# A change to a kernel

A Trainium2 kernel in raw Bass. Each change is traced through the code before it is run; then its result is given, and at the end why.

## The inputs

From the reference program:

~~~python
D_MODEL = 1024
BATCH = 1
SEQ = 256
DEPTH = 2
DEC_BATCH = 1
DEC_SEQ = 256
PAST_LEN = 128
CHUNK = 128
A_GROUPS = 8
A_WIDTH = D_MODEL
A_GROUP_DIM = A_WIDTH // A_GROUPS
B_HEADS = 8
B_HEAD_DIM = D_MODEL // (2 * B_HEADS)
B_WIDTH = B_HEADS * 2 * B_HEAD_DIM
Q_BLOCK = 128
ATTN_SCALE = B_HEAD_DIM ** -0.5
N_BUCKETS = 32
MAX_DIST = 128
D_FF = 2816
CONV_W = 3
EPS = 1e-6
SPLITS = (A_WIDTH, 2 * A_WIDTH, 2 * A_WIDTH + B_WIDTH, 2 * A_WIDTH + 2 * B_WIDTH,
          2 * A_WIDTH + 3 * B_WIDTH, 2 * A_WIDTH + 3 * B_WIDTH + D_MODEL)
IN_COLS = 2 * A_WIDTH + 3 * B_WIDTH + 2 * D_MODEL
kernel_name = "hybrid_sgu_diffattn_encoder"
_drawn_inputs = setup_inputs
def setup_inputs(seed: int = 0) -> dict:
    key = jax.random.key(seed)
    ks = jax.random.split(key, 20)
    f32 = jnp.float32
    nrm = lambda k, shape, scale: jax.random.normal(k, shape, f32) * scale
    return {
        "x_prompt": nrm(ks[0], (BATCH, SEQ, D_MODEL), 1.0),
        "x_sample": nrm(ks[1], (DEC_BATCH, DEC_SEQ, D_MODEL), 1.0),
        "rel_bias": nrm(ks[2], (N_BUCKETS, B_HEADS), 0.5),
        "g_mix": 1.0 + nrm(ks[3], (DEPTH, D_MODEL), 0.02),
        "w_in": nrm(ks[4], (DEPTH, D_MODEL, IN_COLS), D_MODEL ** -0.5),
        "sgu_g": 1.0 + nrm(ks[5], (DEPTH, A_WIDTH), 0.02),
        "sgu_w": nrm(ks[6], (DEPTH, A_GROUPS, CHUNK, CHUNK), 0.5 * CHUNK ** -0.5),
        "sgu_b": 1.0 + nrm(ks[7], (DEPTH, A_GROUPS, CHUNK), 0.1),
        "lam_qk": nrm(ks[8], (DEPTH, 4, B_HEAD_DIM), 0.1),
        "sub_g": 1.0 + nrm(ks[9], (DEPTH, 2 * B_HEAD_DIM), 0.02),
        "w_br": nrm(ks[10], (DEPTH, 2, A_WIDTH, D_MODEL), A_WIDTH ** -0.5),
        "w_out": nrm(ks[11], (DEPTH, D_MODEL, D_MODEL), D_MODEL ** -0.5),
        "g_ffn": 1.0 + nrm(ks[12], (DEPTH, D_MODEL), 0.02),
        "w_up": nrm(ks[13], (DEPTH, D_MODEL, 2 * D_FF), D_MODEL ** -0.5),
        "conv_w": nrm(ks[14], (DEPTH, CONV_W, 2 * D_FF), CONV_W ** -0.5),
        "conv_b": nrm(ks[15], (DEPTH, 2 * D_FF), 0.02),
        "w_down": nrm(ks[16], (DEPTH, D_FF, D_MODEL), D_FF ** -0.5),
        "g_final": 1.0 + nrm(ks[17], (D_MODEL,), 0.02),
    }
def setup_inputs(seed=0):
    import zlib
    import numpy as np
    out = dict(_drawn_inputs(seed))
    spreads = {}
    factors = {'sgu_g': 8.0, 'sub_g': 5.281, 'g_ffn': 3.088, 'conv_b': 2.908, 'g_final': 2.869}
    for name, (base, spread) in spreads.items():
        noise = np.random.default_rng([zlib.crc32(name.encode()), seed]).standard_normal(out[name].shape)
        drawn = base * np.exp(spread * noise) if base else spread * noise
        out[name] = __import__('jax').numpy.asarray(drawn.astype(out[name].dtype))
    for name, factor in factors.items():
        out[name] = (out[name] * factor).astype(out[name].dtype)
    return out
~~~

## The kernel

This version passes the check below. Parts that the changes do not touch are left out, as marked.

~~~python
import math
import numpy as np
import concourse.bass as bass
from concourse import mybir
F32 = mybir.dt.float32
F32R = mybir.dt.float32r
ALU = mybir.AluOpType
ACT = mybir.ActivationFunctionType
AX = mybir.AxisListType
LN_EXP = "natural_log_exp_and_others"
P = 128
D_MODEL = 1024
KT = D_MODEL // P
SEQ = 256
REQS = 2
N = REQS * SEQ
TOK = N // P
DEPTH = 2
HEADS = 8
GROUPS = 8
D_FF = 2816
FT = D_FF // P
CONV_W = 3
EPS = 1e-6
N_BUCKETS = 32
MAX_DIST = 128
ATTN_SCALE = 64 ** -0.5
CW = 256
PAIRS = D_MODEL // CW
# ... lines 30 to 38 left out
S_D = S_F + 2 * FSLOT
SLOTS = S_D + 3 * PAIRS
HALVES = 2 * SLOTS
EVACS = 2 * S_D + 2 * PAIRS
UNITS = 4 * HEADS
assert SLOTS % 2 == 0
def kd(s):
    s %= SLOTS
    return KD_BESIDE if 4 <= s < S_M1 else KD_FIRST if s < 4 else KD_REST
# ... lines 48 to 51 left out
C_FIRST = C_FFN + KT
C_SUB = C_FIRST + KT
C_ONE = C_SUB + 1
C_LAM = C_ONE + 1
C_SUBS = C_LAM + 1
NPAR = C_SUBS + 1
ROWS2 = C_ONE - P
def lam_init(layer):
    return 0.8 - 0.6 * math.exp(-0.3 * layer)
def bucket_onehot():
    f = np.float32
    half = N_BUCKETS // 2
# ... lines 64 to 70 left out
def encoder_kernel(nc, x_prompt, x_sample, rel_bias, g_mix, w_in, sgu_g, sgu_w, sgu_b, lam_qk, sub_g,
                   w_br, w_out, g_ffn, w_up, conv_w, conv_b, w_down, g_final, y_prompt, y_sample):
    onehot = nc.inline_tensor(bucket_onehot(), "bucket_onehot")
    x_spill = nc.dram_tensor("x_spill", [P, KT, N], F32, kind="Internal")
    bias_rows = nc.dram_tensor("bias_rows", [HEADS, 2 * SEQ], F32, kind="Internal")
# ... lines 76 to 79 left out
    raw = [sb(f"raw{i}", 8 * i, [P, 8, CW]) for i in range(2)]
    w_hi = [sb(f"w_hi{i}", 16 + 8 * i, [P, 8, CW], F32R) for i in range(2)]
    w_lo = [sb(f"w_lo{i}", 32 + 8 * i, [P, 8, CW], F32R) for i in range(2)]
    xg_hi = sb("xg_hi", 48, [P, KT, N], F32R)
    xg_lo = sb("xg_lo", 64, [P, KT, N], F32R)
# ... lines 85 to 91 left out
    par_all = small("par_all", [P, DEPTH, NPAR])
    par = small("par", [P, NPAR])
    ident = small("ident", [P, P])
# ... lines 95 to 105 left out
    lam_s = small("lam_s", [P, DEPTH, 2])
    lam_e = small("lam_e", [P, DEPTH, 2])
# ... lines 108 to 118 left out
    x_res = sb("x_res", 135, [P, KT, N])
# ... lines 120 to 148 left out
    par_rows = sb("par_rows", 151, [P, DEPTH, 2, P])
    lam_in = sb("lam_in", 153, [P, DEPTH, 4, 64])
    lam_pr = sb("lam_pr", 155, [P, DEPTH, 2, 64])
    buckets = sb("buckets", 157, [N_BUCKETS, 2 * SEQ - 1])
    table = sb("table", 159, [N_BUCKETS, HEADS])
    bias_v = sb("bias_v", 187, [HEADS, 2 * SEQ])
    gain_fin = sb("gain_fin", 199, [P, D_MODEL])
    y_tok = sb("y_tok", 151, [P, TOK, D_MODEL])
    bank = [nc.alloc_psum_tensor(f"bank{i}", [P, 512], F32) for i in range(8)]
    LOGIT, TRANS, HEAD = 4, 6, 7
    HEAD_SUM = LOGIT
    def f32(ap):
        return ap.bitcast(F32)
# ... lines 162 to 164 left out
    raw_in = [sem(f"raw_in{i}") for i in range(2)]
    hi_split = sem("hi_split")
    lo_vector = sem("lo_vector")
    lo_pool = sem("lo_pool")
    proj_done = sem("proj_done")
    evacuated = sem("evacuated")
    xg_hi_ok, xg_lo_ok = sem("xg_hi_ok"), sem("xg_lo_ok")
# ... lines 172 to 176 left out
    par_ok = sem("par_ok")
# ... lines 178 to 195 left out
    x_in = [sem(f"x_in{t}") for t in range(TOK)]
    x_kept = sem("x_kept")
    lam_in_ok, table_in, bias_out = sem("lam_in_ok"), sem("table_in"), sem("bias_out")
    par_in = [sem(f"par_in{i}") for i in range(DEPTH)]
    setup_t, setup_c, par_t = sem("setup_t"), sem("setup_c"), sem("par_t")
    lam_pr_ok, lam_s_ok, lam_e_ok, lam_ok = sem("lam_pr_ok"), sem("lam_s_ok"), sem("lam_e_ok"), sem("lam_ok")
    gain_in, y_t, y_tok_ok, y_out = sem("gain_in"), sem("y_t"), sem("y_tok_ok"), sem("y_out")
    y_ok = [sem(f"y_ok{i}") for i in range(2)]
    Y_ORDER = range(TOK)
# ... lines 205 to 222 stand in the diff
    def _(sp):
        for t in range(TOK):
            src = (x_prompt, x_sample)[t // 2]
            sp.dma_start(x_tok[:, t, :], src[0, (t % 2) * P:(t % 2 + 1) * P, :]).then_inc(x_in[t], 16)
        for l in range(DEPTH):
            def load(s, src, off=0, n=8):
                sp.wait_ge(lo_vector, l * SLOTS + off + (s + 1))
                sp.wait_ge(lo_pool, l * SLOTS + off + (s + 1))
                sp.dma_start(raw[s % 2][:, 0:n, :], src).then_inc(raw_in[s % 2], 16)
            def block_of(w, col, kt=(0, 8)):
                v = w[bass.ds(l, 1)].rearrange("a (t p) c -> p (a t) c", p=P)
                return v[:, kt[0]:kt[0] + kt[1], bass.ds(col, CW)]
            br = w_br.rearrange("l b k c -> l (b k) c")
# ... lines 236 to 245 stand in the diff
                        sp.wait_ge(sguw_t, l * 2 + 2)
                        sp.wait_ge(bias_out, 16)
                        toeplitz = bass.AP(bias_rows, 0, [[1, P], [2 * SEQ, HEADS], [1, 3 * P]])
                        sp.dma_start(bias_t[:, :, :], toeplitz).then_inc(bias_in, 16)
            for j in range(0, PAIRS // 2):
                for n in range(2):
                    load(S_U + n, block_of(w_in, (2 * j + n) * CW + COL_U), off=2 * j)
            load(S_M1, block_of(w_in, COL_GB))
            load(S_M1 + 1, block_of(br, 0, (KT, KT)))
            gain_row = sgu_g[bass.ds(l, 1)].rearrange("a d -> (a d)").partition_broadcast(P)
            sbias_row = sgu_b[bass.ds(l, 1)].rearrange("a g t -> (a g t)").partition_broadcast(P)
            sp.wait_ge(qk_done, l * UNITS + UNITS)
            sp.dma_start(gain_b[:, :], gain_row)\
              .then_inc(sgu_in, 16)
            sp.dma_start(sbias_b[:, :, :].rearrange("p g t -> p (g t)"), sbias_row)\
# ... lines 261 to 267 left out
            sp.wait_ge(ya_lo_ok, l * 8 + 8)
            sp.dma_start(x_res[:, :, :], x_spill.ap()).then_inc(reloaded, 16)
# ... lines 270 to 279 left out
        sp.wait_ge(lo_vector, DEPTH * SLOTS + 1)
        sp.wait_ge(lo_pool, DEPTH * SLOTS + 1)
        sp.dma_start(raw[0][:, :, :], w_in[0, :, 0:CW].rearrange("(t p) c -> p t c", p=P)).then_inc(raw_in[0], 16)
        sp.wait_ge(g_lo_ok, DEPTH * FT)
        sp.dma_start(gain_fin[:, :], g_final.partition_broadcast(P)).then_inc(gain_in, 16)
        sp.wait_ge(spilled, 16 * DEPTH)
        for n, t in enumerate(Y_ORDER):
            sp.wait_ge(y_ok[n % 2], n // 2 + 1)
            y = (y_prompt, y_sample)[t // 2]
            sp.dma_start(y[0, (t % 2) * P:(t % 2 + 1) * P, :], y_tok[:, t, :]).then_inc(y_out, 16)
        sp.wait_ge(y_out, 16 * TOK)
    @block.gpsimd
    def _(pool):
        nc.gpsimd.memset(ident[:, :], 0.0).then_inc(ident_ok, 1)
# ... lines 294 to 296 left out
        nc.gpsimd.memset(junk[:, :], 0.0).then_inc(lo_pool, 2)
# ... lines 298 to 310 left out
        for l in range(DEPTH):
# ... lines 312 to 316 left out
            def k_parts(p, half):
                t, hi, lo = qk_f32[half], k_hi[(2 * p + half) % 3], k_lo[(2 * p + half) % 3]
                pool.wait_ge(qk_hi_ok, l * 16 + 4 * p + (half + 3))
                for m in range(2):
                    rows = slice(64 * m, 64 * m + 64)
# ... lines 322 to 356 left out
    def _(sc):
        def norm_operands(norm, m, ready, scale):
            sc.wait_ge(evacuated, ready)
            nc.scalar.activation(xg_hi[:, m, :], x_res[:, m, :], ACT.Identity, scale=scale).then_inc(xg_hi_ok, 1)
# ... lines 361 to 364 left out
            nc.scalar.activation(sq[m % 2][:, :], x_res[:, m, :], ACT.Square).then_inc(sq_ok, 1)
        def split_slot(l, s, off=0, n=8, free=True):
            sc.wait_ge(raw_in[s % 2], (l * SLOTS + off) * 8 + 16 * (s // 2 + 1))
            if free:
                sc.wait_ge(proj_done, proj_n(l, s - 2, 1, 2 * off))
            nc.scalar.activation(w_hi[s % 2][:, 0:kd(s), :], raw[s % 2][:, 0:kd(s), :], ACT.Copy).then_inc(hi_split, 1)
            nc.scalar.activation(w_hi[s % 2][:, kd(s):n, :], raw[s % 2][:, kd(s):n, :], ACT.Copy).then_inc(hi_split, 1)
        def norm_rms(norm):
            sc.wait_ge(ss_done, norm + 1)
            nc.scalar.activation(ln_buf[:, :], bank[HEAD][:, :], ACT.Ln, scale=1.0 / D_MODEL, bias=eps[:, :])\
# ... lines 375 to 416 stand in the diff
                split_slot(l, s, off, n, free)
            def qk_hi(p, o):
                h, t = 2 * p + o % 2, qk_f32[o % 2]
                sc.wait_ge(evacuated, evac_n(l, slot_evac(S_R + 4 * p + o // 2, o % 2)))
                if h >= 3:
                    sc.wait_ge(qk_done, l * UNITS + 4 * (h - 2))
                if (p, o) == (0, 3):
                    sc.wait_ge(spilled, l * 16 + 16)
                for m in range(2):
                    rows, other = slice(64 * m, 64 * m + 64), slice(64 - 64 * m, 128 - 64 * m)
                    dst = (q_st if o < 2 else k_hi)[h % 3]
                    last = nc.scalar.activation(dst[rows, m, :], t[rows, :], ACT.Copy)
                    if o >= 2:
                        last = nc.scalar.activation(dst[other, m, :], t[rows, :], ACT.Copy)
                last.then_inc(qk_hi_ok, 1)
            def exps(r, i):
                a = 8 * r + i
                sc.wait_ge(max_ok, l * UNITS + a + 1)
                for m in range(2):
                    nc.scalar.activation(logit[i % 2][:, m, :], logit[i % 2][:, m, :], ACT.Exp,
# ... lines 437 to 446 left out
            def head_out(h):
                if h:
                    sc.wait_ge(yb_lo_ok, l * HEADS + h)
                sc.wait_ge(pv_done, l * 16 + 2 * h + 2)
                nc.scalar.activation(head_o[:, :], bank[HEAD][:, :], ACT.Copy).then_inc(head_o_ok, 1)
                sc.wait_ge(head_o_ok, l * HEADS + h + 1)
                nc.scalar.activation(head_sq[:, :], head_o[:, :], ACT.Square).then_inc(head_sq_ok, 1)
            def head_norm(h):
                sc.wait_ge(head_ss, l * HEADS + h + 1)
                nc.scalar.activation(head_rms[:, :], bank[HEAD_SUM][:, :], ACT.Ln, scale=1.0 / P, bias=eps[:, :])\
                  .then_inc(head_ln_ok, 1)
                sc.wait_ge(head_ln_ok, l * HEADS + h + 1)
                nc.scalar.activation(head_rms[:, :], head_rms[:, :], ACT.Exp, scale=-0.5).then_inc(head_rms_ok, 1)
            def head_hi(h):
                sc.wait_ge(head_y_ok, l * HEADS + h + 1)
                nc.scalar.activation(yb_hi[:, h, :], head_o[:, :], ACT.Copy).then_inc(yb_hi_ok, 1)
            def va_squares(p, half):
                sc.wait_ge(evacuated, evac_n(l, slot_evac(S_R + 4 * p + 3, half)))
# ... lines 465 to 470 left out
            def attention_window(r, i):
# ... lines 472 to 484 left out
                    exps(r, i + 1)
                elif r + 1 < PAIRS:
                    exps(r + 1, 0)
                if i == 6:
                    head_out(2 * r)
            for i in range(8):
                if i % 2 == 0:
# ... lines 492 to 497 stand in the diff
                    for b in range(2):
                        sc.wait_ge(sguw_t, l * 2 + b + 1)
                        nc.scalar.activation(sgu_t[:, 4 * b:4 * b + 4, :],
                                             bank[LOGIT + b][:, :].rearrange("p (g t) -> p g t", g=4), ACT.Copy)\
                          .then_inc(sguw_ok, 1)
                if i == 7:
                    va_squares(0, 0)
# ... lines 505 to 525 left out
            def sigmoid(s, off, half):
                sc.wait_ge(evacuated, evac_n(l, slot_evac(s, half)) + 2 * off)
                nc.scalar.activation(gate[half][:, :], gate[half][:, :], ACT.Sigmoid).then_inc(gate_ok, 1)
            def gating_hi(j, half):
                sc.wait_ge(mix_y_ok, l * 8 + j * 2 + (half + 1))
                nc.scalar.activation(ya_hi[:, bass.ds(2 * j + half, 1), :].rearrange("p a n -> p (a n)"),
                                     mix[half][:, :], ACT.Copy).then_inc(ya_hi_ok, 1)
# ... lines 533 to 590 left out
            def gated_hi(i, half):
                sc.wait_ge(gated_ok, (l * FSLOT + i) * 2 + (half + 1))
                nc.scalar.activation(g_hi[:, bass.ds(2 * i + half, 1), :].rearrange("p a n -> p (a n)")
                                     if not isinstance(i, int) else g_hi[:, 2 * i + half, :],
                                     gated[half][:, :], ACT.Copy).then_inc(g_hi_ok, 1)
# ... lines 596 to 599 left out
            for j in range(PAIRS):
# ... lines 601 to 603 left out
                for half in range(2):
                    m = 2 * j + half
                    norm_operands(2 * l + 2, m, evac_n(l, down_evac(j, half)), par[:, C_NEXT + m:C_NEXT + m + 1])
        sc.wait_ge(ss_done, 2 * DEPTH + 1)
        nc.scalar.activation(ln_buf[:, 0:TOK], bank[HEAD][:, :].rearrange("p (t q) -> p t q", t=TOK)[:, :, 0], ACT.Ln,
                             scale=1.0 / D_MODEL, bias=eps[:, :]).then_inc(log_ok, 1)
        sc.wait_ge(log_ok, 2 * DEPTH + 1)
        nc.scalar.activation(rms_col[:, :], ln_buf[:, 0:TOK], ACT.Exp, scale=-0.5).then_inc(rms_ok, 1)
        sc.wait_ge(rms_ok, 2 * DEPTH + 1)
        sc.wait_ge(y_tok_ok, KT)
        for t in Y_ORDER[1::2]:
            nc.scalar.activation(y_tok[:, t, :], y_tok[:, t, :], ACT.Copy, scale=rms_col[:, t:t + 1]).then_inc(y_ok[1], 1)
    @block.vector
    def _(ve):
        nc.vector.memset(ones[:, :], 1.0).then_inc(consts, 1)
        nc.vector.memset(eps[:, :], EPS).then_inc(consts, 1)
        nc.vector.memset(par_all[:, :, C_ONE:C_ONE + 1], 1.0).then_inc(lo_vector, 2)
        def take_parameters(l):
# ... lines 622 to 628 stand in the diff
            ve.wait_ge(evacuated, ready)
            ve.wait_ge(xg_hi_ok, norm * KT + (m + 1))
# ... lines 631 to 685 stand in the diff
                nc.vector.tensor_tensor(w_lo[p_][:, 0:kd(s), :], raw[p_][:, 0:kd(s), :], f32(w_hi[p_][:, 0:kd(s), :]),
                                        ALU.subtract).then_inc(lo_vector, 1)
            def qk_lo(p, o):
                h, t = 2 * p + o % 2, qk_f32[o % 2]
                hi, lo = ((q_st, q_st) if o < 2 else (k_hi, k_lo))
                ve.wait_ge(qk_hi_ok, l * 16 + 4 * p + (o + 1))
                for m in range(2):
                    rows, other = slice(64 * m, 64 * m + 64), slice(64 - 64 * m, 128 - 64 * m)
                    last = nc.vector.tensor_tensor(lo[h % 3][other, m, :], t[rows, :], f32(hi[h % 3][rows, m, :]),
                                                   ALU.subtract)
                last.then_inc(qk_lo_vector, 1)
            def per_token(ap, t, n):
                return rms_col[:, t:t + 2].unsqueeze(2).to_broadcast([P, 2, n])
            def evac_round(p, n, half):
                s = S_R + 4 * p + n
                b = bank[2 * (s % 2) + half]
                ve.wait_ge(proj_done, proj_n(l, s, half))
                if n < 2:
# ... lines 704 to 709 left out
                    nc.vector.tensor_tensor(qk_f32[half][:, :], b[:, :], rms[:, :], ALU.mult).then_inc(evacuated, 1)
                else:
# ... lines 712 to 718 left out
                    nc.vector.tensor_tensor(dst, b[:, :].rearrange("p (t c) -> p t c", t=2),
                                            per_token(rms_col, t, CW), ALU.mult).then_inc(evacuated, 1)
            def softmax_in(r, i):
# ... lines 722 to 726 left out
                last = 3 * P - 1 - (P - qt * P)
                rel = bias_t[:, head:head + 1, last:last - SEQ if last >= SEQ else None:-1].to_broadcast([P, 2, SEQ])
                nc.vector.scalar_tensor_tensor(
                    logit[i % 2][:, :, :], bank[LOGIT + i % 2][:, :].rearrange("p (m k) -> p m k", m=2),
                    ATTN_SCALE, rel, ALU.mult, ALU.add).then_inc(biased, 1)
# ... lines 732 to 734 left out
            def softmax_out(r, i):
# ... lines 736 to 739 left out
                nc.vector.tensor_tensor(map_wt[i % 2][:, :], map_wt[i % 2][:, :], par[:, C_ONE:C_LAM + 1], ALU.mult)\
# ... lines 741 to 744 left out
                nc.vector.tensor_scalar(attn[i % 2][:, :], logit[i % 2][:, 1, :], map_wt[i % 2][:, 1:2], None,
                                        ALU.mult).then_inc(map1_ok, 1)
                ve.wait_ge(map1_ok, l * UNITS + a + 1)
                nc.vector.scalar_tensor_tensor(attn[i % 2][:, :], logit[i % 2][:, 0, :], map_wt[i % 2][:, 0:1],
                                               attn[i % 2][:, :], ALU.mult, ALU.add).then_inc(attn_ok, 1)
            def head_y_(h):
                if h:
                    ve.wait_ge(yb_lo_ok, l * HEADS + h)
                ve.wait_ge(head_rms_ok, l * HEADS + h + 1)
                nc.vector.scalar_tensor_tensor(head_o[:, :], head_o[:, :], par[:, C_SUBS:C_SUBS + 1],
                                               head_rms[:, :], ALU.mult, ALU.mult).then_inc(head_y_ok, 1)
            def head_lo(h):
# ... lines 757 to 763 stand in the diff
                if 1 <= i <= 4:
                    qk_lo(0, i - 1)
                evac_round(0, i // 2, i % 2)
                if i == 2:
# ... lines 768 to 773 stand in the diff
                for i in range(8):
                    if i % 2 == 0:
                        split(4 * (r + 1) + i // 2 + 1)
                    softmax_out(r, i)
                    if i + 1 < 8:
                        softmax_in(r, i + 1)
                    elif r + 1 < PAIRS:
# ... lines 781 to 793 left out
                    else:
                        s, half = S_U + i // 2, i % 2
                        ve.wait_ge(proj_done, proj_n(l, s, half))
                        nc.vector.tensor_tensor(u_t[:, i, :], bank[2 * (s % 2) + half][:, :], rms[:, :], ALU.mult)\
                          .then_inc(evacuated, 1)
                    if r == PAIRS - 1 and i == 3:
                        ve.wait_ge(va_sq_ok, l * 16 + 16)
                        nc.vector.tensor_reduce(va_rms[:, :], va_sq[:, :, :], AX.X, ALU.add).then_inc(va_sum_ok, 1)
            head_y_(HEADS - 2)
            head_lo(HEADS - 2)
            def spatial_gating(j, last_head=False):
# ... lines 805 to 808 left out
                for t in range(TOK):
                    nc.vector.scalar_tensor_tensor(
                        va_n[:, t, :], va[:, bass.ds(j, 1), t, :].rearrange("p a c -> p (a c)"), va_rms[:, t:t + 1],
                        gain_b[:, bass.ds(j * CW, CW)], ALU.mult, ALU.mult).then_inc(va_n_ok, 1)
                split(S_M1 + 1, off=2 * j)
                for half in range(2):
                    ve.wait_ge(evacuated, evac_n(l, slot_evac(S_M1 - 1, half)) + 4 * j)
                    ve.wait_ge(proj_done, proj_n(l, S_M1, half, 4 * j))
                    nc.vector.tensor_tensor(gate[half][:, :], bank[half][:, :], rms[:, :], ALU.mult)\
                      .then_inc(evacuated, 1)
# ... lines 819 to 931 left out
            for j in range(PAIRS):
# ... lines 933 to 935 left out
                for half in range(2):
                    m = 2 * j + half
                    ve.wait_ge(proj_done, proj_n(l, S_D + 3 * j + 2, half))
                    nc.vector.tensor_tensor(x_res[:, m, :], bank[2 * (j % 2) + half][:, :], x_res[:, m, :], ALU.add)\
                      .then_inc(evacuated, 1)
                    split_x(2 * l + 2, m, evac_n(l, down_evac(j, half)), par[:, C_NEXT + m:C_NEXT + m + 1])
        ve.wait_ge(gain_in, 16)
        for m in range(KT):
            ve.wait_ge(y_t, m + 1)
            nc.vector.tensor_tensor(y_tok[:, :, m * P:(m + 1) * P],
                                    bank[Y_BANKS[m % 5]][:, :].rearrange("p (t c) -> p t c", t=TOK),
                                    gain_fin[:, m * P:(m + 1) * P].unsqueeze(1).to_broadcast([P, TOK, P]),
                                    ALU.mult).then_inc(y_tok_ok, 1)
        ve.wait_ge(y_tok_ok, KT)
        ve.wait_ge(rms_ok, 2 * DEPTH + 1)
        for t in Y_ORDER[0::2]:
            nc.vector.tensor_scalar(y_tok[:, t, :], y_tok[:, t, :], rms_col[:, t:t + 1], None, ALU.mult)\
              .then_inc(y_ok[0], 1)
    @block.tensor
    def _(pe):
        pe.wait_ge(ident_ok, 2)
        pe.wait_ge(consts, 2)
        def turn_parameters(l):
# ... lines 959 to 989 stand in the diff
            def split_ready_rest(s, off=0):
                pe.wait_ge(lo_pool, l * SLOTS + off + (s + 3))
            def product(out, s, half, x_hi, x_lo, kt, k0=0, first=True, last=True, before_k=None, k_pool=None):
                cols, w = slice(half * P, (half + 1) * P), s % 2
                for k in range(kt):
                    if k == kd(s) and k_pool is not None:
                        k_pool()
                    if before_k is not None:
                        before_k(k)
                    a = k0 + k
                    nc.tensor.matmul(out, w_hi[w][:, k, cols], x_hi[:, a, :], start=first and k == 0, stop=False)
                    nc.tensor.matmul(out, w_hi[w][:, k, cols], x_lo[:, a, :], start=False, stop=False)
                    mm = nc.tensor.matmul(out, w_lo[w][:, k, cols], x_hi[:, a, :], start=False,
                                          stop=last and k == kt - 1)
                return mm
# ... lines 1005 to 1012 stand in the diff
                    split_ready(s, off)
                bank_free(s, half, off)
                product(bank[2 * w + half][:, :], s, half, x_hi, x_lo, KT, before_k=before_k,
                        k_pool=(lambda: split_ready_rest(s, off)) if half == 0 else None).then_inc(proj_done, 1)
            def token_half(s, half):
                w = s % 2
                if half == 0:
                    split_ready(s)
                bank_free(s, half)
                for a in range(2):
                    t = slice((2 * half + a) * P, (2 * half + a + 1) * P)
                    out = bank[2 * w + half][:, a * CW:(a + 1) * CW]
                    for k in range(KT):
                        if k == kd(s) and half == 0 and a == 0:
                            split_ready_rest(s)
                        nc.tensor.matmul(out, xg_hi[:, k, t], w_hi[w][:, k, :], start=k == 0, stop=False)
                        nc.tensor.matmul(out, xg_lo[:, k, t], w_hi[w][:, k, :], start=False, stop=False)
                        mm = nc.tensor.matmul(out, xg_hi[:, k, t], w_lo[w][:, k, :], start=False, stop=k == KT - 1)
                mm.then_inc(proj_done, 1)
# ... lines 1032 to 1034 left out
            def logits(r, i):
# ... lines 1036 to 1044 left out
                if a >= 10 and a % 4 == 2:
                    pe.wait_ge(head_ln_ok, l * HEADS + (a - 6) // 4)
                q0 = req * SEQ + qt * P
                for m in range(2):
                    for k_part in (k_hi, k_lo):
                        mm = nc.tensor.matmul(bank[LOGIT + i % 2][:, m * SEQ:(m + 1) * SEQ], q_st[h][:, m, q0:q0 + P],
                                              k_part[h][:, m, req * SEQ:(req + 1) * SEQ],
                                              start=k_part is k_hi, stop=k_part is k_lo)
                mm.then_inc(qk_done, 1)
            def turn(r, i):
# ... lines 1055 to 1058 left out
                for kt in range(2):
                    mm = nc.tensor.transpose(bank[TRANS][:, kt * P:(kt + 1) * P], attn[i % 2][:, kt * P:(kt + 1) * P],
                                             ident[:, :])
                mm.then_inc(trans_done, 1)
            def values(r, j):
                hh, req, st, n = j // 2, j % 2, r % 2, 4 * r + j
                pe.wait_ge(attn_t_ok, l * UNITS + 2 * n + 2)
                if j == 0:
                    pe.wait_ge(evacuated, evac_n(l, slot_evac(S_R + 4 * r + 2, 1)))
                if req == 0 and n:
                    pe.wait_ge(head_o_ok, l * HEADS + n // 2)
                for kt in range(2):
                    mm = nc.tensor.matmul(bank[HEAD][:, req * SEQ:(req + 1) * SEQ],
                                          v_tok[st][:, 2 * req + kt, hh * P:(hh + 1) * P], attn_t[j % 2][:, kt, :],
                                          start=kt == 0, stop=kt == 1)
                mm.then_inc(pv_done, 1)
            def head_sum(h):
                pe.wait_ge(head_sq_ok, l * HEADS + h + 1)
                pe.wait_ge(biased, l * UNITS + min(4 * h + 9, UNITS))
                nc.tensor.matmul(bank[HEAD_SUM][:, :], ones[:, :], head_sq[:, :], start=True, stop=True).then_inc(head_ss, 1)
            def x_ready(norm):
# ... lines 1080 to 1100 stand in the diff
                            if g % 4 == 3:
                                mm.then_inc(sguw_t, 1)
            pe.wait_ge(rms_col_ok, l + 1)
            logits(0, 0)
            logits(0, 1)
            for r in range(PAIRS):
                for i in range(8):
                    n, half = i // 2, i % 2
                    s = S_R + 4 * (r + 1) + n
                    if n < 2 or r == PAIRS - 1:
                        feature_half(s, half, xg_hi, xg_lo)
# ... lines 1112 to 1115 left out
                    elif r:
# ... lines 1117 to 1129 left out
            def mixing(j):
                pe.wait_ge(va_n_ok, l * 16 + 4 * j + 4)
                if isinstance(j, int):
                    pe.wait_ge(head_ln_ok, l * HEADS + HEADS)
                for half in range(2):
                    for n in range(TOK):
                        mm = nc.tensor.matmul(bank[LOGIT + half][:, n * P:(n + 1) * P], va_n[:, n, half * P:(half + 1) * P],
                                              sgu_t[:, bass.ds(2 * j + half, 1), :].rearrange("p a t -> p (a t)"),
                                              start=True, stop=True)
                    mm.then_inc(mixed, 1)
# ... lines 1140 to 1145 left out
            feature_half(S_M1 + 1, 0, yb_hi, yb_lo,
                         before_k=lambda k: pe.wait_ge(yb_lo_ok, l * HEADS + (k + 1)))
# ... lines 1148 to 1173 left out
            with pe.Fori(1, FSLOT) as i:
                for n in range(2):
                    for half in range(2):
                        feature_half(S_F + n, half, xg_hi, xg_lo, 2 * i)
            with pe.Fori(0, PAIRS // 2) as jj:
                for jn in range(2):
                    for c, (k0, n) in enumerate(DCH):
                        s = S_D + 3 * jn + c
                        split_ready(s, 6 * jj)
                        for half in range(2):
                            if c == 0:
                                if jn == 0:
                                    pe.wait_ge(evacuated, evac_n(l, slot_evac(S_D - 2, half)) + jj * 4)
                                else:
                                    pe.wait_ge(evacuated, evac_n(l, slot_evac(S_D - 1, half)) + jj * 4)
                            if half == 0:
                                pe.wait_ge(g_lo_ok, l * FT + (k0 + n))
                            product(bank[2 * jn + half][:, :], s, half, g_hi, g_lo, n, k0, first=c == 0, last=c == 2,
                                    k_pool=(lambda: split_ready_rest(s, 6 * jj)) if half == 0 else None)\
                                .then_inc(proj_done, 1)
        for m in range(KT):
            if m == 6:
                pe.wait_ge(sum_ok, (2 * DEPTH + 1) * (KT - 1))
                for t in range(TOK):
# ... lines 1198 to 1204 stand in the diff
                mm = nc.tensor.transpose(bank[Y_BANKS[m % 5]][:, t * P:(t + 1) * P], x_res[:, m, t * P:(t + 1) * P],
                                         ident[:, :])
            mm.then_inc(y_t, 1)
    block.__exit__(None, None, None)
_INS = ["x_prompt", "x_sample", "rel_bias", "g_mix", "w_in", "sgu_g", "sgu_w", "sgu_b", "lam_qk", "sub_g",
        "w_br", "w_out", "g_ffn", "w_up", "conv_w", "conv_b", "w_down", "g_final"]
_OUTS = [((1, SEQ, D_MODEL), "float32"), ((1, SEQ, D_MODEL), "float32")]
# ... lines 1212 to 1225 left out
~~~

## The check

Each version is built for the chip and then run in the instruction-level simulator with its race detector on. The run must end, and the outputs must be finite and agree with the reference within bounds. A version can fail by a data race, a semaphore race, a deadlock, NaN or inf, wrong values, a read of memory that it has not written, or a refusal by the build. The simulator fills memory that was never written with NaN and refuses most reads of bytes that still belong to an earlier tile.

## Change 1, to the kernel above

~~~diff
--- before.py
+++ after.py
@@ -205,18 +205,34 @@
     Y_BANKS = (4, 5, 6, 0, 1)
     PAR_LOADS = 7
     X_BANK = (2, 3, 4, 5, 6, 7, 2, 3)
-    KEPT_LATE = (5, 4, 3, 2)
-    SETUP_EVACS = KT
+    KEPT = (0, 1, 6, 7, 5, 4, 3, 2)
     def evac_n(l, e):
-        return l * EVACS + (SETUP_EVACS + e + 1)
+        return l * EVACS + (e + 1)
     def slot_evac(s, half):
         return 2 * s + half
     def down_evac(pair, half):
         return 2 * S_D + 2 * pair + half
     def proj_n(l, s, half, off=0):
         return l * HALVES + off + (2 * s + half + 1)
+    def par_bank(l):
+        return bank[TRANS if l else 0]
     def units(i):
         return i // 4, (i // 2) % 2, i % 2
+    def load_parameters(queue, l):
+        cw = conv_w[l].rearrange("j (t p) -> (j t) p", p=P)
+        nxt = g_mix[l + 1] if l + 1 < DEPTH else g_final
+        rows = [(cw, CONV_W * 2 * FT), (conv_b[l].rearrange("(t p) -> t p", p=P), 2 * FT),
+                (nxt.rearrange("(t p) -> t p", p=P), KT), (g_ffn[l].rearrange("(t p) -> t p", p=P), KT),
+                (g_mix[l].rearrange("(t p) -> t p", p=P), KT), (sub_g[l:l + 1, :], 1)]
+        at = 0
+        for src, n in rows:
+            done = 0
+            while done < n:
+                k = min(n - done, P - (at + done) % P)
+                b, r = divmod(at + done, P)
+                queue.dma_start(par_rows[r:r + k, l, b, :], src[done:done + k, :]).then_inc(par_in[l], 16)
+                done += k
+            at += n
     block = nc.Block()
     block.__enter__()
     @block.sync
@@ -236,10 +252,21 @@
             mixing_w = sgu_w[bass.ds(l, 1)].rearrange("a g t s -> t (a g) s")
             for p in range(PAIRS):
                 for n, col in enumerate((COL_Q, COL_K, COL_VB, COL_VA)):
+                    if (l, p, n) == (0, 0, 1):
+                        sp.wait_ge(raw_in[0], 16)
                     load(S_R + 4 * p + n, block_of(w_in, col + CW * p))
+                    if (l, p, n) == (0, 0, 1):
+                        for layer in range(1, DEPTH):
+                            load_parameters(sp, layer)
+                        sp.dma_start(buckets[:, :], onehot.ap()).then_inc(table_in, 16)
+                        sp.dma_start(table[:, :], rel_bias).then_inc(table_in, 16)
+                        for layer in range(DEPTH):
+                            sp.dma_start(lam_in[:, layer, :, :].rearrange("p a d -> p (a d)"),
+                                         lam_qk[layer].rearrange("a d -> (a d)").partition_broadcast(P))\
+                              .then_inc(lam_in_ok, 16)
                     if (p, n) == (0, 2):
                         sp.wait_ge(xg_lo_ok, l * 16 + 8)
-                        sp.wait_ge(x_kept, len(KEPT_LATE))
+                        sp.wait_ge(x_kept, KT)
                         sp.dma_start(x_spill.ap(), x_res[:, :, :]).then_inc(spilled, 16)
                         sp.dma_start(sgu_raw[:, :, :], mixing_w).then_inc(sguw_in, 16)
                     if (p, n) == (1, 0):
@@ -375,42 +402,24 @@
               .then_inc(log_ok, 1)
             sc.wait_ge(log_ok, norm + 1)
             nc.scalar.activation(rms[:, :], ln_buf[:, :], ACT.Exp, scale=-0.5).then_inc(rms_ok, 1)
-        for l in range(DEPTH):
-            cw = conv_w[l].rearrange("j (t p) -> (j t) p", p=P)
-            nxt = g_mix[l + 1] if l + 1 < DEPTH else g_final
-            rows = [(cw, CONV_W * 2 * FT), (conv_b[l].rearrange("(t p) -> t p", p=P), 2 * FT),
-                    (nxt.rearrange("(t p) -> t p", p=P), KT), (g_ffn[l].rearrange("(t p) -> t p", p=P), KT),
-                    (g_mix[l].rearrange("(t p) -> t p", p=P), KT), (sub_g[l:l + 1, :], 1)]
-            at = 0
-            for src, n in rows:
-                done = 0
-                while done < n:
-                    k = min(n - done, P - (at + done) % P)
-                    b, r = divmod(at + done, P)
-                    nc.scalar.dma_start(par_rows[r:r + k, l, b, :], src[done:done + k, :]).then_inc(par_in[l], 16)
-                    done += k
-                at += n
-            nc.scalar.dma_start(lam_in[:, l, :, :].rearrange("p a d -> p (a d)"),
-                         lam_qk[l].rearrange("a d -> (a d)").partition_broadcast(P)).then_inc(lam_in_ok, 16)
-        nc.scalar.dma_start(buckets[:, :], onehot.ap()).then_inc(table_in, 16)
-        nc.scalar.dma_start(table[:, :], rel_bias).then_inc(table_in, 16)
+        load_parameters(nc.scalar, 0)
+        nc.scalar.preload_act_table_set(LN_EXP)
         sc.wait_ge(consts, 2)
         sc.wait_ge(setup_c, 2)
         for m in range(KT):
-            sc.wait_ge(setup_t, m + 1 if m < KT - 2 else m + 2)
+            if m in (2, 3):
+                if m == 2:
+                    sc.wait_ge(raw_in[0], 16)
+                part = slice(0, kd(0)) if m == 2 else slice(kd(0), KT)
+                nc.scalar.activation(w_hi[0][:, part, :], raw[0][:, part, :], ACT.Copy).then_inc(hi_split, 1)
+            sc.wait_ge(setup_t, m + 1)
             nc.scalar.activation(xg_hi[:, m, :], bank[X_BANK[m]][:, :], ACT.Identity,
                                  scale=par_all[:, 0, C_FIRST + m:C_FIRST + m + 1]).then_inc(xg_hi_ok, 1)
-            if m == 2:
-                split_slot(0, 0, free=False)
         for t in range(TOK):
             if t:
                 sc.wait_ge(sq_ok, t * (KT // TOK))
             nc.scalar.activation(x_sq[:, :], x_tok[:, t, :], ACT.Square, accum_out=x_ssq[:, t:t + 1])\
               .then_inc(sq_ok, KT // TOK)
-        sc.wait_ge(lam_s_ok, 1)
-        nc.scalar.activation(lam_e[:, :, :], lam_s[:, :, :], ACT.Exp).then_inc(lam_e_ok, 1)
-        sc.wait_ge(setup_c, 2 * DEPTH + 1)
-        nc.scalar.dma_start(bias_rows.ap()[:, 0:2 * SEQ - 1], bias_v[:, 0:2 * SEQ - 1]).then_inc(bias_out, 16)
         for l in range(DEPTH):
             nc.scalar.preload_act_table_set(LN_EXP)
             def split(s, off=0, n=8, free=True):
@@ -492,6 +501,11 @@
                     split(i // 2 + 1, free=i // 2 + 1 >= 2)
                 if i == 1:
                     norm_rms(2 * l)
+                if (l, i) == (0, 4):
+                    sc.wait_ge(lam_s_ok, 1)
+                    nc.scalar.activation(lam_e[:, :, :], lam_s[:, :, :], ACT.Exp).then_inc(lam_e_ok, 1)
+                    sc.wait_ge(setup_c, 2 * DEPTH + 1)
+                    nc.scalar.dma_start(bias_rows.ap()[:, 0:2 * SEQ - 1], bias_v[:, 0:2 * SEQ - 1]).then_inc(bias_out, 16)
                 if 1 <= i <= 4:
                     qk_hi(0, i - 1)
                 if i == 5:
@@ -622,7 +636,7 @@
             for b in range(2):
                 ve.wait_ge(par_t, 2 * l + b + 1)
                 n = P if b == 0 else ROWS2
-                nc.vector.tensor_copy(par_all[:, l, b * P:b * P + n], bank[b][:, 0:n])\
+                nc.vector.tensor_copy(par_all[:, l, b * P:b * P + n], par_bank(l)[:, b * P:b * P + n])\
                   .then_inc(setup_c, 1)
         take_parameters(0)
         def split_x(norm, m, ready, gain):
@@ -631,55 +645,57 @@
             nc.vector.scalar_tensor_tensor(xg_lo[:, m, :], x_res[:, m, :], gain, f32(xg_hi[:, m, :]),
                                            ALU.mult, ALU.subtract).then_inc(xg_lo_ok, 1)
         def keep_x(m):
-            return nc.vector.tensor_copy(x_res[:, m, :], bank[X_BANK[m]][:, :])
+            nc.vector.tensor_copy(x_res[:, m, :], bank[X_BANK[m]][:, :]).then_inc(x_kept, 1)
         ve.wait_ge(setup_c, 2)
         for m in range(KT):
             ve.wait_ge(xg_hi_ok, m + 1)
             nc.vector.scalar_tensor_tensor(xg_lo[:, m, :], bank[X_BANK[m]][:, :], par_all[:, 0, C_FIRST + m:C_FIRST + m + 1],
                                            f32(xg_hi[:, m, :]), ALU.mult, ALU.subtract).then_inc(xg_lo_ok, 1)
             if m < 2:
-                keep_x(m).then_inc(evacuated, 3)
-            if m == 2:
-                for l in range(1, DEPTH):
-                    take_parameters(l)
-                ve.wait_ge(setup_t, KT - 1)
-                nc.vector.tensor_copy(bias_v[:, 0:2 * SEQ - 1], bank[0][0:HEADS, 0:2 * SEQ - 1]).then_inc(setup_c, 1)
-                ve.wait_ge(hi_split, 1)
-                nc.vector.tensor_tensor(w_lo[0][:, 0:kd(0), :], raw[0][:, 0:kd(0), :], f32(w_hi[0][:, 0:kd(0), :]),
-                                        ALU.subtract).then_inc(lo_vector, 1)
-        for m in (KT - 2, KT - 1):
-            keep_x(m).then_inc(evacuated, 1)
-        for m in KEPT_LATE:
-            keep_x(m).then_inc(x_kept, 1)
+                keep_x(m)
+        ve.wait_ge(hi_split, 1)
+        nc.vector.tensor_tensor(w_lo[0][:, 0:kd(0), :], raw[0][:, 0:kd(0), :], f32(w_hi[0][:, 0:kd(0), :]),
+                                ALU.subtract).then_inc(lo_vector, 1)
+        for m in KEPT[2:5]:
+            keep_x(m)
         ve.wait_ge(sq_ok, KT)
         for t in range(TOK):
             diag = nc.vector.tensor_scalar(sq_sum[:, t * P:(t + 1) * P], ident[:, :], x_ssq[:, t:t + 1], None, ALU.mult)
         diag.then_inc(sum_ok, KT - 1)
-        ve.wait_ge(lam_in_ok, 16 * DEPTH)
-        pairs = lam_in[:, :, :, :].rearrange("p l (m two) d -> p l m two d", two=2)
+        for m in KEPT[5:]:
+            keep_x(m)
+        def first_parameters():
+            for layer in range(1, DEPTH):
+                take_parameters(layer)
+            ve.wait_ge(setup_t, KT + 1)
+            nc.vector.tensor_copy(bias_v[:, 0:2 * SEQ - 1], bank[LOGIT][0:HEADS, 0:2 * SEQ - 1]).then_inc(setup_c, 1)
+            ve.wait_ge(lam_in_ok, 16 * DEPTH)
+            pairs = lam_in[:, :, :, :].rearrange("p l (m two) d -> p l m two d", two=2)
+            for layer in range(DEPTH):
+                nc.vector.tensor_tensor(lam_pr[:, layer], pairs[:, layer, :, 0, :], pairs[:, layer, :, 1, :], ALU.mult)\
+                  .then_inc(lam_pr_ok, 1)
+            ve.wait_ge(lam_pr_ok, DEPTH)
+            nc.vector.tensor_reduce(lam_s[:, :, :], lam_pr[:, :, :, :], AX.X, ALU.add).then_inc(lam_s_ok, 1)
+        def first_lambda():
+            ve.wait_ge(lam_e_ok, 1)
+            for layer in range(DEPTH):
+                nc.vector.tensor_tensor(lam_s[:, layer, 0:1], lam_e[:, layer, 1:2], lam_e[:, layer, 0:1], ALU.subtract)\
+                  .then_inc(lam_ok, 1)
+            ve.wait_ge(lam_ok, DEPTH)
+            for layer in range(DEPTH):
+                nc.vector.tensor_scalar(par_all[:, layer, C_LAM:C_LAM + 1], lam_s[:, layer, 0:1], -lam_init(layer), None, ALU.add)\
+                  .then_inc(lam_ok, 1)
+            ve.wait_ge(setup_c, 2 * DEPTH)
+            for layer in range(DEPTH):
+                nc.vector.tensor_scalar(par_all[:, layer, C_SUBS:C_SUBS + 1], par_all[:, layer, C_SUB:C_SUB + 1],
+                                        1.0 - lam_init(layer), None, ALU.mult).then_inc(lam_ok, 1)
+            ve.wait_ge(lam_ok, 3 * DEPTH)
         for l in range(DEPTH):
-            nc.vector.tensor_tensor(lam_pr[:, l], pairs[:, l, :, 0, :], pairs[:, l, :, 1, :], ALU.mult)\
-              .then_inc(lam_pr_ok, 1)
-        ve.wait_ge(lam_pr_ok, DEPTH)
-        nc.vector.tensor_reduce(lam_s[:, :, :], lam_pr[:, :, :, :], AX.X, ALU.add).then_inc(lam_s_ok, 1)
-        ve.wait_ge(lam_e_ok, 1)
-        for l in range(DEPTH):
-            nc.vector.tensor_tensor(lam_s[:, l, 0:1], lam_e[:, l, 1:2], lam_e[:, l, 0:1], ALU.subtract)\
-              .then_inc(lam_ok, 1)
-        ve.wait_ge(lam_ok, DEPTH)
-        for l in range(DEPTH):
-            nc.vector.tensor_scalar(par_all[:, l, C_LAM:C_LAM + 1], lam_s[:, l, 0:1], -lam_init(l), None, ALU.add)\
-              .then_inc(lam_ok, 1)
-        ve.wait_ge(setup_c, 2 * DEPTH)
-        for l in range(DEPTH):
-            nc.vector.tensor_scalar(par_all[:, l, C_SUBS:C_SUBS + 1], par_all[:, l, C_SUB:C_SUB + 1],
-                                    1.0 - lam_init(l), None, ALU.mult).then_inc(lam_ok, 1)
-        ve.wait_ge(lam_ok, 3 * DEPTH)
-        for l in range(DEPTH):
-            par_of_l = par_all[:, bass.ds(l, 1), :].rearrange("p a c -> p (a c)")
-            ve.wait_ge(xg_lo_ok, l * 16 + 8)
-            nc.vector.tensor_copy(par[:, :], par_of_l)\
-              .then_inc(par_ok, 1)
+            def take_layer():
+                nc.vector.tensor_copy(par[:, :], par_all[:, l, :]).then_inc(par_ok, 1)
+            if l:
+                ve.wait_ge(xg_lo_ok, l * 16 + 8)
+                take_layer()
             def split(s, off=0):
                 p_ = s % 2
                 ve.wait_ge(hi_split, 2 * (l * SLOTS + off) + (2 * s + 1))
@@ -757,7 +773,6 @@
                 ve.wait_ge(yb_hi_ok, l * HEADS + h + 1)
                 nc.vector.tensor_tensor(yb_lo[:, h, :], head_o[:, :], f32(yb_hi[:, h, :]), ALU.subtract)\
                   .then_inc(yb_lo_ok, 1)
-            ve.wait_ge(par_ok, l + 1)
             for i in range(8):
                 if i % 2 == 0:
                     split(i // 2 + 1)
@@ -768,6 +783,12 @@
                     ve.wait_ge(rms_t, l + 1)
                     nc.vector.tensor_copy(rms_col[:, :], bank[HEAD][:, :].rearrange("p (t q) -> p t q", t=TOK)[:, :, 0])\
                       .then_inc(rms_col_ok, 1)
+                if (l, i) == (0, 3):
+                    first_parameters()
+                if (l, i) == (0, 5):
+                    first_lambda()
+                    take_layer()
+            ve.wait_ge(par_ok, l + 1)
             for r in range(PAIRS):
                 if r == 0:
                     softmax_in(0, 0)
@@ -959,31 +980,58 @@
             pe.wait_ge(par_in[l], 16 * PAR_LOADS)
             for b in range(2):
                 n = P if b == 0 else ROWS2
-                nc.tensor.transpose(bank[b][:, 0:n], par_rows[0:n, l, b, :], ident[0:n, 0:n])\
+                nc.tensor.transpose(par_bank(l)[:, b * P:b * P + n], par_rows[0:n, l, b, :], ident[0:n, 0:n])\
                   .then_inc(par_t, 1)
         def turn_x(t, m):
             return nc.tensor.transpose(bank[X_BANK[m]][:, t * P:(t + 1) * P], x_tok[:, t, m * P:(m + 1) * P], ident[:, :])
+        def keep_busy(n):
+            for _ in range(n):
+                nc.tensor.transpose(bank[1][:, 0:P], ident[:, :], ident[:, :])
+        keep_busy(18)
         for t in range(TOK - 1):
             pe.wait_ge(x_in[t], 16)
             for m in range(KT - 2):
                 turn_x(t, m)
+            keep_busy(5)
         turn_parameters(0)
         pe.wait_ge(x_in[TOK - 1], 16)
         for m in range(KT - 2):
             turn_x(TOK - 1, m).then_inc(setup_t, 1)
-        for l in range(1, DEPTH):
-            pe.wait_ge(setup_c, 2 * l)
-            turn_parameters(l)
-        pe.wait_ge(table_in, 32)
-        pe.wait_ge(setup_c, 2 * DEPTH - 1)
-        nc.tensor.matmul(bank[0][0:HEADS, 0:2 * SEQ - 1], table[:, :], buckets[:, :], start=True, stop=True)\
-          .then_inc(setup_t, 1)
-        for m in (KT - 2, KT - 1):
-            pe.wait_ge(evacuated, 3 * (m - KT + 3))
-            for t in range(TOK):
-                last = turn_x(t, m)
-            last.then_inc(setup_t, 1)
-        pe.wait_ge(setup_c, 2 * DEPTH + 1)
+        keep_busy(14)
+        def first_slot():
+            halves = [slice(half * P, (half + 1) * P) for half in range(2)]
+            def high(k, w, x):
+                for half in range(2):
+                    nc.tensor.matmul(bank[half][:, :], w[:, k, halves[half]], x[:, k, :],
+                                     start=k == 0 and x is xg_hi, stop=False)
+            pe.wait_ge(setup_c, 2)
+            for k in range(KT - 2):
+                pe.wait_ge(hi_split, 1 if k < kd(0) else 2)
+                pe.wait_ge(xg_hi_ok, k + 1)
+                high(k, w_hi[0], xg_hi)
+            for m in (KT - 2, KT - 1):
+                pe.wait_ge(x_kept, m - KT + 3)
+                for t in range(TOK):
+                    last = turn_x(t, m)
+                last.then_inc(setup_t, 1)
+            for k in range(KT - 2):
+                pe.wait_ge(xg_lo_ok, k + 1)
+                high(k, w_hi[0], xg_lo)
+            for k in (KT - 2, KT - 1):
+                pe.wait_ge(xg_hi_ok, k + 1)
+                high(k, w_hi[0], xg_hi)
+            for k in (KT - 2, KT - 1):
+                pe.wait_ge(xg_lo_ok, k + 1)
+                high(k, w_hi[0], xg_lo)
+            for half in range(2):
+                for k in range(KT):
+                    if half == 0 and k == 0:
+                        pe.wait_ge(lo_vector, 3)
+                    if half == 0 and k == kd(0):
+                        pe.wait_ge(lo_pool, 3)
+                    mm = nc.tensor.matmul(bank[half][:, :], w_lo[0][:, k, halves[half]], xg_hi[:, k, :],
+                                          start=False, stop=k == KT - 1)
+                mm.then_inc(proj_done, 1)
         for l in range(DEPTH):
             def split_ready(s, off=0):
                 pe.wait_ge(lo_vector, l * SLOTS + off + (s + 3))
@@ -1005,8 +1053,10 @@
             def bank_free(s, half, off=0):
                 if s >= 2:
                     pe.wait_ge(evacuated, evac_n(l, slot_evac(s - 2, half)) + 2 * off)
+                elif l:
+                    pe.wait_ge(evacuated, evac_n(l, 2 * s + half - 4))
                 else:
-                    pe.wait_ge(evacuated, evac_n(l, 2 * s + half - 4))
+                    pe.wait_ge(x_kept, 3 + half)
             def feature_half(s, half, x_hi, x_lo, off=0, before_k=None):
                 w = s % 2
                 if half == 0:
@@ -1080,21 +1130,31 @@
                 return lambda k: pe.wait_ge(xg_lo_ok, norm * KT + (k + 1))
             for n in range(4):
                 for half in range(2):
-                    if n < 2:
+                    if (l, n) == (0, 0):
+                        if half == 0:
+                            first_slot()
+                    elif n < 2:
                         feature_half(S_R + n, half, xg_hi, xg_lo,
                                      before_k=x_ready(2 * l) if n + half == 0 else None)
                     else:
                         token_half(S_R + n, half)
                     if n == 0 and half == 1:
-                        pe.wait_ge(par_ok, l + 1)
                         sum_partitions(2 * l)
                     if n == 1 and half == 0:
                         pe.wait_ge(rms_ok, 2 * l + 1)
                         for t in range(TOK):
                             mm = nc.tensor.transpose(bank[HEAD][:, t * P:(t + 1) * P], rms[:, t * P:(t + 1) * P], ident[:, :])
                         mm.then_inc(rms_t, 1)
+                    if (l, n, half) == (0, 1, 1):
+                        pe.wait_ge(x_kept, KT)
+                        for layer in range(1, DEPTH):
+                            turn_parameters(layer)
+                        pe.wait_ge(table_in, 32)
+                        nc.tensor.matmul(bank[LOGIT][0:HEADS, 0:2 * SEQ - 1], table[:, :], buckets[:, :], start=True, stop=True)\
+                          .then_inc(setup_t, 1)
                     if n == 2 and half == 0:
                         pe.wait_ge(sguw_in, l * 16 + 16)
+                        pe.wait_ge(setup_c, 2 * DEPTH + 1)
                         for g in range(GROUPS):
                             mm = nc.tensor.transpose(bank[LOGIT + g // 4][:, (g % 4) * P:(g % 4 + 1) * P], sgu_raw[:, g, :],
                                                      ident[:, :])
@@ -1198,7 +1258,7 @@
                     mm = nc.tensor.matmul(bank[HEAD][:, t * P:(t + 1) * P], sq_sum[:, t * P:(t + 1) * P], ones[:, :],
                                           start=True, stop=True)
                 mm.then_inc(ss_done, 1)
-            pe.wait_ge(evacuated, SETUP_EVACS + (DEPTH - 1) * EVACS + down_evac(m // 2, m % 2) + 1)
+            pe.wait_ge(evacuated, (DEPTH - 1) * EVACS + down_evac(m // 2, m % 2) + 1)
             if m >= 5:
                 pe.wait_ge(y_tok_ok, m - 4)
             for t in range(TOK):
~~~

### Trace

1. Hunks in order.
 - Constants: `SETUP_EVACS` is dropped, `evac_n` becomes `l * EVACS + (e + 1)`; `KEPT`, `par_bank` (bank 0 for layer 0, bank 6 for layer 1) and `load_parameters` are added.
 - SP queue: waits `raw_in[0] >= 16` before its second load; the layer 1 parameters, buckets, table and `lam_in` move here; the spill waits `x_kept >= KT`.
 - Scalar: only layer 0 parameter loads remain; the first slot is split inside the `xg_hi` loop; `lam_e` and `bias_rows` move to (l, i) = (0, 4).
 - Vector: `keep_x` always increments `x_kept`; `first_parameters` runs at i = 3, `first_lambda` and `take_layer` at i = 5.
 - Tensor: `keep_busy` on bank 1; `first_slot`; the layer 1 parameter and bias turns go after n = 1; `bank_free` uses `x_kept` for l = 0; the final wait loses `SETUP_EVACS`.

2. `evacuated` count. Earlier setup gave 3 + 3 + 1 + 1 = 8 = KT. Now `keep_x` increments only `x_kept`, so setup gives 0, and `evac_n` and the final wait both drop 8. The other waits printed go through `evac_n`. `norm_operands` and `split_x` take `ready` from it.

3. `x_kept` order. X_BANK = (2,3,4,5,6,7,2,3). Vector keeps m = 0 (bank 2) and 1 (bank 3) inside the loop, then KEPT[2:5] = 6, 7, 5 (banks 2, 3, 7), then 4, 3, 2 (banks 6, 5, 4). Turning m = 6 waits `x_kept >= 1`, m = 7 waits 2. `bank_free(s=1, half)` waits 3 and 4: m = 6 out of bank 2, m = 7 out of bank 3. Slot 1 uses banks 2 and 3. All increments come from Vector in order, so each count names one copy.

4. Does the first-slot wait chain close a circle? Vector's loop at m = 6 waits `xg_hi_ok >= 7`. Scalar at m = 6 waits `setup_t >= 7`; six come from the last token's turns, the seventh from m = 6 in `first_slot`. Tensor reaches that after k = 0..5 highs, needing `hi_split` 2 and `xg_hi_ok` 6. Scalar issues the splits before m = 2 and m = 3, needing `raw_in[0] >= 16`, SP's first load. That load waits `lo_vector >= 1` and `lo_pool >= 1`; the start memsets give 2 each. No circle.

5. Scalar's and Vector's reads during those turns. For m = 6, bank 2 was read by Scalar (m = 0) before `xg_hi_ok` 1, and by Vector (`xg_lo`, `keep_x`) before `x_kept` 1. Vector's copy follows the `xg_lo` on the same in-order queue and waited on Scalar. Bank 2 is free.

6. Banks 0 and 1 for `first_slot`. Parameters of layer 0 are in bank 0, columns 0..P+ROWS2, read by Vector; `pe.wait_ge(setup_c, 2)` precedes the first matmul. Bank 1 holds only `keep_busy` transposes, read by nobody and issued by the same engine. Transpose of `ident` needs `ident_ok` 2, waited for. An fp32 transpose sets bits, but the group's k = 0 high matmul of `xg_hi` has start. The `keep_busy(5)` blocks sit before that.

7. Accumulation in `first_slot`. `start=k == 0 and x is xg_hi` is true once per half, banks 0 and 1 separately. Each half gets w_hi·x_hi for k 0..7, w_hi·x_lo for 0..5 then 6, 7, and w_lo·x_hi 0..7, with stop at k = 7. Turns of m = 6, 7 go to banks 2 and 3 between. Waits `xg_lo_ok >= k+1` and `xg_hi_ok >= 7, 8` are met. `lo_vector >= 3`: 2 + Vector's split; `lo_pool >= 3` likewise from the unshown Pool split. `proj_done` rises 1 per half: 2, as `proj_n(0,0,half)` asks.

8. Does Vector's slot 0 split come before anything waiting on Tensor? It comes after the m loop; m = 7 needs Tensor's turns, which precede the `lo_vector` wait. The wait closes.

9. SP: `if (l, p, n) == (0, 0, 1): sp.wait_ge(raw_in[0], 16)`, then load 1: `lo_vector >= 2` from the initial 2. Then layer 1 parameters. Load n = 2 into raw[0] waits `lo_vector >= 3`, after slot 0's subtract. The spill waits `xg_lo_ok >= 8` and `x_kept >= 8`. `x_kept` has 8 increments: 0, 1, 6, 7, 5, 4, 3, 2. Good.

10. Is the `par_rows` space shared? `par_rows` sits at 151 KiB, `lam_in` 153, `lam_pr` 155, `buckets` 157, `table` 159, `bias_v` 187. `x_res` is at 135, 16 KiB: ends at 151. `par_rows` is therefore clear of it. What else lives at 151..160 lies in left-out lines. The new risk is that these setup tensors now live through the first slots. Who writes there early in layer 0?

11. The first writers in layer 0: `qk_f32`, `q_st`, `k_hi`, `k_lo`, `v_tok`, `va`, `sgu_raw`, `bias_t`, `logit`. `qk_hi` at (0, 3) waits `spilled`, so `k_hi[1]` plausibly lies over `x_res` (135..151), and x_res ends below 151. The addresses are unprinted. Vector's i = 3 runs `first_parameters` after `qk_lo(0, 2)` and `evac_round(0, 1, 1)`, and Scalar's `qk_hi(0, 0)` to `qk_hi(0, 2)` run earlier than that. An overlap of `q_st` with `par_rows` or `lam_in` cannot be decided from the printed lines.

12. `bias_v` at 187: written by Vector at i = 3, read by the Scalar-queue DMA after `setup_c >= 5`. SP's `bias_t` load waits `bias_out >= 16` and `sguw_t`, so bias rows precede it.

13. `setup_c` counts: layer 0 gives 2, layer 1 gives 4, the bias copy 5. Tensor at (l, n=2, half=0) waits `setup_c >= 5` before overwriting banks 4 and 5 with sgu turns. Bank 4 held the bias matmul.

14. Deadlock test around i = 3. Vector's `first_parameters` waits `par_t >= 4`, from Tensor after slot 1 half 1. That needs `x_kept >= KT` (Vector, before the layer loop), `par_in[1] >= 112`, `table_in >= 32`. Slot 1 half 1 needs slot 1 splits (Vector i = 0, `split(1)`). Vector's i = 2 `split(2)` waits `hi_split` for slot 2; Scalar's split of slot 2 at i = 2 waits `proj_done >= proj_n(0,0,1) = 2`, free. Vector's `evac_round(0,1,1)` waits `proj_done` 4, already from Tensor. Then Tensor does the turns, bias, and token half 2.0, which waits for slot 2 splits (Vector i = 2, past), then the `sguw_in` wait. The sgu load is queued on SP after load 2 and the spill; no dependence on i = 3.
 - Vector i = 2 waits `rms_t >= 1`, issued by Tensor after n = 1, half 0, before the turns. Bank 7 at that point: x m = 5 was kept third from `KEPT[2:5]`. The `sum_partitions` write to bank 7 needs `sum_ok`, which Vector raises after KEPT[:5], and the keep of 5 precedes it in order. Increment on `diag`, after `sq_ok`. Closed.

15. Scalar at i = 4: split(3) (i even), then waits `lam_s_ok` (Vector i = 3). Split(3) waits `proj_done >= 4`: given. Vector i = 3 runs `qk_lo(0,2)`, which needs `qk_hi(0,2)` from Scalar i = 3; that waits `evacuated >= evac_n(slot 1, half 0) = 3`, Vector i = 2. Fine. Order on Vector at i = 3: qk_lo, evac_round, then parameters. Scalar's `setup_c >= 5` follows `lam_s_ok`. Then `qk_hi(0, 3)` waits `evacuated >= 4` and `spilled >= 16`. Vector i = 4: `split(3)` needs Scalar's i = 4 split, issued before the wait; `qk_lo(0, 3)` needs `qk_hi_ok` 4, after the bias DMA issue. `evac_round(0,2,0)` waits `proj_done >= 5`, token half on Tensor, which precedes the sgu turns. No circle: Vector i = 5 waits `lam_e_ok`, already issued.
 - For half 1 of n = 2, Tensor first waits `setup_c >= 5`, from Vector i = 3. Vector i = 5 waits `proj_done >= 6`. Fine.

16. Bank 6 for layer 1's parameters: TRANS, formerly x m = 4, kept before `x_kept >= 8`. `turn` on bank 6 comes after logits and softmax, hence after Vector's copy. `LOGIT` bank 4 held m = 2, the last kept.

17. `lam_ok`: `first_lambda` reads `par_all[..., C_SUB]` after `setup_c >= 4`. C_LAM and C_SUBS columns: ROWS2 = C_ONE − P, so the copies stop before C_ONE. `take_layer` copies par for l = 0 after `lam_ok >= 6`, with `par_ok >= 1` awaited before the softmax. Who reads `par` earlier on other engines? The removed `pe.wait_ge(par_ok, l+1)` guarded `sum_partitions`, which reads ones and `sq_sum`. For l = 1, `take_layer` overwrites `par` after `xg_lo_ok >= 16`; the last `par[C_NEXT]` Scalar reads raise `xg_hi_ok`, which `split_x` awaited. Scalar's later par readers follow Vector results. Pool's use of `par` is unshown.

18. Was `par_ok` also protecting bank 7 on Tensor? Its removal leaves `sum_ok` and, for layer 1, bank 7's earlier users finished well before. Closed as far as printed.

19. `exps` table: `preload_act_table_set(LN_EXP)` occurs early; Copy, Identity and Square are filler. The early `lam_e` Exp now follows `norm_rms`, in one set.

20. Forecast: the printed waits balance. Riskiest is the longer life of the setup tensors at 151..160 and 187, where addresses are hidden; among visible accesses it is `first_slot` overwriting bank 0, closed by `pe.wait_ge(setup_c, 2)`. A pass is expected, with residual room for an overlap race.

Verdict before the run: it passes the check (chance of passing: 70 in 100).

### Result

The version failed with a data race.

~~~text
PsumBankConflict: PSUM bank conflict (core 0): DVE READ(bank0) and the earlier PE WRITE(bank0) both use PSUM bank 0, partitions 0-31, and nothing orders them: the earlier instruction is PE instruction #53 and engine DVE is only synchronized with PE instructions through #52.
Prior Instruction I-5297 :  PE Matmult out=[dt.float32@bank0_set+128:[[512, 128], [1, 73]]] in=[dt.float32@ident_60_set:[[128, 73], [1, 73]], dt.float32@par_rows_137_set+128:[[512, 73], [1, 128]]] start_tensor_calc=True stop_tensor_calc=True is_transpose=True tile_size=(128, 128) tile_position=(0, 0)  update:S[par_t]++1
Current Instruction I-2799 : DVE TensorCopy wait:S[par_t]>=1 out=[dt.float32@par_all_58_set:[[408, 128], [1, 128]]] in=[dt.float32@bank0_set:[[512, 128], [1, 128]]]  update:S[setup_c]++1
~~~

## Trying a fix

The PE line is the second parameter transpose of layer 0: bank 0 from column 128, `ROWS2` = 73 columns. The DVE line is `take_parameters` copying columns 0 to 127 after `par_t >= 1`. That count covers only the first transpose, #52, so #53 may still write bank 0 while DVE reads it. Disjoint columns do not help: the Trainium skill's PSUM page keeps engines apart by bank and quadrant. The wait sufficed while the halves had `bank[0]` and `bank[1]`; `par_bank(l)` put both in one bank. Layer 1 repeats this in bank 6. The first copy must wait for both transposes, `par_t >= 2 * l + 2`. Changing that one wait serves both layers and leaves bank 1 to `keep_busy`.

~~~diff
--- before.py
+++ after.py
@@ -635,5 +635,5 @@
         def take_parameters(l):
             for b in range(2):
-                ve.wait_ge(par_t, 2 * l + b + 1)
+                ve.wait_ge(par_t, 2 * l + 2)
                 n = P if b == 0 else ROWS2
                 nc.vector.tensor_copy(par_all[:, l, b * P:b * P + n], par_bank(l)[:, b * P:b * P + n])\
~~~

Both copies of a layer now follow both transposes into its bank. Tensor issues the two transposes with no wait on Vector between them, so the larger count closes no circle, and layer 1 cannot supply layer 0's increments because its turns come far later. `setup_c` counts stay 2, 4 and 5. The remaining risk is a second fault hidden by this early stop, likeliest an address overlap with the setup tensors in left-out lines. A pass is more likely than not. Chance of passing: 73 in 100.

The patched version passed the check.

The run confirms that the wait for both transposes removes the conflict and that no second fault stops this check; the patched version was not run on a chip. The patch cures the fault and keeps the rest of the change. It gives up the overlap of a layer's first copy with its second transpose. Separate banks for the two halves would keep that overlap, but `keep_busy` would then need to stay clear of theirs.

## Why change 1 failed

The deciding rule is in the Trainium skill, PSUM: two engines in one bank and 32-partition quadrant at once collide even at disjoint columns; the hardware raises an error and colliding reads mostly return wrong data. Before the change each half had its own bank, so a wait for that half's transpose was enough. On hardware the failing version's copy can raise that error and read wrong data whenever the two overlap in time; no chip run is shown.

The trace in hindsight. Step 6 missed the fault, though its sentence is true: "Parameters of layer 0 are in bank 0, columns 0..P+ROWS2, read by Vector; `pe.wait_ge(setup_c, 2)` precedes the first matmul." It checked only the reuse of bank 0 afterwards and left unchecked whether filling and reading it were ordered. Step 16 did the same for bank 6: it checked the old tenant and later use, not the `par_t` waits. The failing copy's wait stands as context in the hunk whose next lines change `bank[b]` to `par_bank(l)`.

The `par_t >= 4` of step 14 is the wait of the second copy in `first_parameters`; in the failing version the first copy waits only for 3, and step 14 did not look at it. Step 13 holds: `setup_c >= 5` guards the overwriting of banks 4 and 5, since the copies add 2, 2 and 1.

Step 20 said that "the printed waits balance", which is false for the first `par_t` wait of each layer. It ranked unprinted addresses as the main risk, while the fault lay in printed lines; the patched version passed with those addresses unchanged.

Two slips decided nothing. Step 17 gave the wait before layer 1's `take_layer` as `xg_lo_ok >= 16`, but `l * 16 + 8` is 24 there. Step 10 put every other tenant of 151..160 in left-out lines, but the printed `y_tok` also starts at 151; its writes come only after the layer loop.

To carry over. When a change packs outputs that had separate PSUM banks into one bank, recheck every per-output wait: a reader on another engine must be ordered against every write to that bank and quadrant, whatever the columns. Either the reader waits for the write, or the write waits for the reader.
